# A change to a kernel

A Trainium2 kernel in Tile. Each change is traced through the code before it is run; then its result is given, and at the end why.

## The inputs

From the reference program:

~~~python
D_MODEL = 1024
BATCH = 1
SEQ = 256
DEPTH = 1
GRID_W = 64
N_MEM = 256
EPS = 1e-6
ATT_HEADS = 8
ATT_KV_HEADS = 2
ATT_HEAD_DIM = 64
ATT_WIDTH = ATT_HEADS * ATT_HEAD_DIM
KV_WIDTH = ATT_KV_HEADS * ATT_HEAD_DIM
ROPE_THETA = 10000.0
Q_BLOCK = 128
SGU_GROUPS = 4
SGU_WIDTH = 512
SGU_GROUP_CH = SGU_WIDTH // SGU_GROUPS
SGU_CHUNK = 128
IN_COLS = ATT_WIDTH + 2 * KV_WIDTH + 2 * SGU_WIDTH + 2 * D_MODEL
X_HEADS = 4
X_HEAD_DIM = 128
X_WIDTH = X_HEADS * X_HEAD_DIM
N_GROUPS = 4
EXPERTS_PER_GROUP = 4
N_EXPERTS = N_GROUPS * EXPERTS_PER_GROUP
TOP_K = 2
D_EXPERT = 512
DEPTH_2 = 2
N_MIXERS = 4
HEADS_PER_GROUP = 4
GROUP_WIDTH = D_MODEL // N_MIXERS
HD = GROUP_WIDTH // HEADS_PER_GROUP
MIX_WIDTH = N_MIXERS * GROUP_WIDTH
NSA_HEADS = HEADS_PER_GROUP
NSA_CMP_LEN = 32
NSA_CMP_STRIDE = 16
NSA_CMP_HIDDEN = 4 * HD
NSA_SEL_LEN = 64
NSA_TOPK = 16
NSA_WINDOW = 512
DIFF_HEADS = HEADS_PER_GROUP
DIFF_QK_DIM = HD // 2
DIFF_V_DIM = HD
GLA_HEADS = HEADS_PER_GROUP
HG_DK = HD
def setup_inputs(seed=0):
    out = dict(first_inputs(seed))
    for name, value in second_inputs(seed + 1).items():
        if name != "x":
            out[name + "_2"] = value
    return out
def setup_inputs(seed=0):
    import zlib
    import numpy as np
    out = dict(_drawn_inputs(seed))
    spreads = {}
    factors = {'nsa_qk_gain_2': 3.591,
     'diff_qk_gain_2': 3.562,
     'gla_norm_2': 2.947,
     'hgrn_norm_2': 3.634,
     'ple_norm_2': 19.249,
     'diff_lambda_2': 2.776,
     'diff_norm_2': 4.055}
    for name, (base, spread) in spreads.items():
        noise = np.random.default_rng([zlib.crc32(name.encode()), seed]).standard_normal(out[name].shape)
        drawn = base * np.exp(spread * noise) if base else spread * noise
        out[name] = __import__('jax').numpy.asarray(drawn.astype(out[name].dtype))
    for name, factor in factors.items():
        out[name] = (out[name] * factor).astype(out[name].dtype)
    return out
~~~

## The kernel

This version passes the check below. Parts that the changes do not touch are left out, as marked.

~~~python
# ... lines 1 to 5 stand in the diff
from concourse import mybir
from concourse._compat import with_exitstack
F32 = mybir.dt.float32
F32R = mybir.dt.float32r
I32 = mybir.dt.int32
U32 = mybir.dt.uint32
AF = mybir.ActivationFunctionType
# ... lines 13 to 15 left out
S = 256
# ... lines 17 to 27 left out
def _constants():
# ... lines 29 to 31 left out
    c["ident"] = np.eye(128, dtype=f)
    c["fold"] = np.eye(64, dtype=f)[r % 64]
# ... lines 34 to 51 left out
    sg = np.stack([-ss, ss], -1).reshape(S, 64)
    c["sin"] = sg.reshape(2, 128, 64).transpose(1, 0, 2).reshape(128, 128)
# ... lines 54 to 81 left out
def _layout(i):
# ... lines 83 to 105 left out
    gu = np.stack([i["w_gate"][0], i["w_up"][0]], 1).reshape(16, 2, 2, 4, 128, 512)
    a["w_gu1"] = gu.transpose(0, 1, 2, 4, 3, 5)
    a["w_d1"] = i["w_down"][0].reshape(16, 4, 128, 2, 512).transpose(0, 3, 2, 1, 4)
# ... lines 109 to 134 left out
    gu = np.stack([i["moe_w_gate_2"][0], i["moe_w_up_2"][0]], 1).reshape(8, 2, 2, 4, 128, 7, 512)
    a["w_gu2"] = gu.transpose(0, 5, 1, 2, 4, 3, 6)
    a["w_d2"] = i["moe_w_down_2"][0].reshape(8, 7, 2, 2, 128, D).transpose(0, 1, 2, 4, 3, 5)
    a["lb"] = i["hgrn_lb_logits_2"].reshape(1, 512)
    return {k: np.ascontiguousarray(v) for k, v in a.items()}
class _Prog:
    def __init__(self, ctx, tc, io, dump):
        self.tc, self.nc, self.io, self.dump_to = tc, tc.nc, io, dump
# ... lines 143 to 149 stand in the diff
        self.psC = pool("psC", 2, space=PSUM)
        self.consts = self.cp.tile([128, _CW], F32, name="consts")
        nc.sync.dma_start(self.consts, io["consts"])
# ... lines 153 to 168 stand in the diff
        return self.consts[:, o:o + w]
    def dump(self, name, ap):
        if self.dump_to and name in self.dump_to:
            self.nc.sync.dma_start(self.io["dump_" + name], ap)
    def t8(self, name, dt=F32):
        return self.sp.tile([128, 2048], dt, name=name, tag="t8", bufs=self.counts["t8"])
    def t4(self, name, shape, dt=F32):
        return self.tn("t4", name, shape, dt)
    def tn(self, tag, name, shape, dt=F32):
        return self.sp.tile(shape, dt, name=name, tag=tag, bufs=self.counts[tag])
    def bank(self, pool, name):
# ... lines 180 to 186 stand in the diff
        nc = self.nc
        wh = self.hlp.tile([128, 2048], F32R, name="wh")
        wl = self.hlp.tile([128, 2048], F32R, name="wl")
        nc.scalar.copy(wh[:, :cols], w[:, :cols])
        nc.vector.tensor_tensor(wl[:, :cols], w[:, :cols], wh[:, :cols].bitcast(F32), op=ALU.subtract)
        return wh, wl
    def weights(self, ap, kt):
        w = self.load(ap.rearrange("p k c -> p (k c)"))
        return tuple(t.rearrange("p (k c) -> p k c", k=kt) for t in self.split(w))
    def mm3(self, out, lhs, rhs, first, last):
        nc = self.nc
        nc.tensor.matmul(out, lhs[0], rhs[1], start=first, stop=False)
        nc.tensor.matmul(out, lhs[1], rhs[0], start=False, stop=False)
        nc.tensor.matmul(out, lhs[0], rhs[0], start=False, stop=last)
    def proj_t(self, out, w, m, xt, kt):
        for k in range(kt):
            self.mm3(out, [t[:, k, m * 128:(m + 1) * 128] for t in w], [t[:, k, :] for t in xt], k == 0, k == kt - 1)
    def proj(self, out, w, xt, t, kt):
        for k in range(kt):
            self.mm3(out, [a[:, k, t * 128:(t + 1) * 128] for a in xt], [a[:, k, :] for a in w], k == 0, k == kt - 1)
# ... lines 207 to 221 left out
    def rms_scale(self, x):
# ... lines 223 to 228 left out
        xs = self.t8("xs").rearrange("p (t d) -> p t d", t=2)
# ... lines 230 to 232 left out
    def split_evac(self, hi, lo, src, scale=None):
        nc = self.nc
        if scale is None:
            nc.scalar.copy(hi, src)
            nc.vector.tensor_tensor(lo, src, hi.bitcast(F32), op=ALU.subtract)
        else:
            nc.scalar.activation(hi, src, AF.Identity, scale=scale)
            nc.vector.scalar_tensor_tensor(lo, src, scale, hi.bitcast(F32), op0=ALU.mult, op1=ALU.subtract)
    def transposed(self, xs, gain, pool=None):
        nc = self.nc
        hi = self.t8("xth", F32R).rearrange("p (k t) -> p k t", k=8)
        lo = self.t8("xtl", F32R).rearrange("p (k t) -> p k t", k=8)
        pool = pool or self.psC
        for k2 in range(4):
            ps = self.bank(pool, "ps_tr").rearrange("p (k t) -> p k t", k=2)
            for k in range(2):
                for t in range(2):
                    nc.tensor.transpose(ps[:, k, t * 128:(t + 1) * 128],
                                        xs[:, t, (2 * k2 + k) * 128:(2 * k2 + k + 1) * 128], self.ident)
            for k in range(2):
                kk = 2 * k2 + k
                self.split_evac(hi[:, kk], lo[:, kk], ps[:, k], gain[:, kk:kk + 1])
# ... lines 255 to 257 left out
    def mixer1(self):
        nc, io = self.nc, self.io
        rows = self.t8("rows1")
# ... lines 261 to 268 left out
        for g in range(2):
            w = self.weights(w_in[g], 8)
            ps = self.bank(self.psA, "ps_u").rearrange("p (m t) -> p m t", m=2)
# ... lines 272 to 274 left out
        for g in range(2):
            w = self.weights(w_in[2 + g], 8)
            ps = self.bank(self.psA, "ps_v").rearrange("p (t c) -> p t c", t=2)
# ... lines 278 to 282 left out
        for g in range(3):
            w = self.weights(w_in[4 + g], 8)
            ps = self.bank(self.psA, "ps_q").rearrange("p (t c) -> p t c", t=2)
# ... lines 286 to 295 left out
        for t in range(2):
            st = self.sp.tile([128, 6], F32, name="bnst")
# ... lines 298 to 305 left out
        for n, g in (("q", "g_q"), ("k", "g_k")):
            gr = row(g)
            ct = self.sp.tile([128, 2, 64], F32, name="cos_" + n, bufs=1)
            st = self.sp.tile([128, 2, 64], F32, name="sin_" + n, bufs=1)
# ... lines 310 to 324 left out
        for t in range(2):
            sq = self.sp.tile([128, 10, 64], F32, name="sq")
            for n, h0, h1 in (("q", 0, 8), ("k", 8, 10)):
                ct, st = tab[n]
# ... lines 329 to 339 left out
        ps = self.bank(self.psC, "ps_k").rearrange("p (k t) -> p k t", k=2)
# ... lines 341 to 351 left out
        o_h = self.t4("o_h", [128, 4, 256], F32R)
        o_l = self.t4("o_l", [128, 4, 256], F32R)
# ... lines 354 to 393 left out
        for g in range(2):
            wa = self.weights(io["w_att"][g], 4)
            ws = self.weights(io["w_sgu"][g], 4)
            for m in range(4):
# ... lines 398 to 405 left out
                nc.vector.scalar_tensor_tensor(m_l[:, mm], tmp[:, 0], 0.5, m_h[:, mm].bitcast(F32),
                                               op0=ALU.mult, op1=ALU.subtract)
        for g in range(4):
            w = self.weights(io["w_out"][g], 8)
            ps = self.bank(self.psA, "ps_r").rearrange("p (t c) -> p t c", t=2)
# ... lines 411 to 415 left out
    def attend(self, sc, kts, scale):
# ... lines 417 to 429 left out
        ps = self.bank(self.psB, "ps_p").rearrange("p (k t) -> p k t", k=2)
        for t in range(2):
            for k in range(kts):
                nc.tensor.transpose(ps[:, k, t * 128:(t + 1) * 128], pr[:, t, k * 128:(k + 1) * 128], self.ident)
        p_t = self.sp.tile([128, 2, 256], F32, name="p_t", bufs=3)
        nc.scalar.copy(p_t, ps)
        return p_t
    def cross_kv(self):
        nc, io = self.nc, self.io
        mem = self.t8("mem").rearrange("p (t d) -> p t d", t=2)
# ... lines 440 to 443 left out
        for g in range(2):
            w = self.weights(io["w_ckv"][g], 8)
            ps = self.bank(self.psA, "ps_ck").rearrange("p (m t) -> p m t", m=2)
            for m in range(2):
                self.proj_t(ps[:, m], w, m, mt, 8)
            nc.scalar.copy(self.ck_t[:, 2 * g:2 * g + 2], ps)
        for g in range(2):
            w = self.weights(io["w_ckv"][2 + g], 8)
            ps = self.bank(self.psA, "ps_cv").rearrange("p (t c) -> p t c", t=2)
            for t in range(2):
                self.proj(ps[:, t], w, mt, t, 8)
            nc.scalar.copy(self.cv[:, :, g * 256:(g + 1) * 256], ps)
    def cross(self):
        nc, io = self.nc, self.io
        xt = self.transposed(self.rms_scale(self.x), self.gcols[:, 1])
        q_t = self.t4("q_t", [128, 4, 256])
        for g in range(2):
            w = self.weights(io["w_cq"][g], 8)
            ps = self.bank(self.psA, "ps_cq").rearrange("p (m t) -> p m t", m=2)
            for m in range(2):
                self.proj_t(ps[:, m], w, m, xt, 8)
            nc.scalar.copy(q_t[:, 2 * g:2 * g + 2], ps)
        o_h = self.t4("o_h", [128, 4, 256], F32R)
        o_l = self.t4("o_l", [128, 4, 256], F32R)
        for h in range(4):
            sc = self.bank(self.psB, "ps_s").rearrange("p (t k) -> p t k", t=2)
# ... lines 470 to 472 left out
            ps_o = self.bank(self.psC, "ps_o")
            for kt in range(2):
                nc.tensor.matmul(ps_o[:, :256], self.cv[:, kt, h * 128:(h + 1) * 128], p_t[:, kt], start=kt == 0, stop=kt == 1)
            self.split_evac(o_h[:, h], o_l[:, h], ps_o[:, :256])
        for g in range(2):
            w = self.weights(io["w_co"][g], 4)
            for t in range(2):
                ps = self.bank(self.psA, "ps_co")
                self.proj(ps, w, (o_h, o_l), t, 4)
# ... lines 482 to 484 left out
    def logits(self, xs, gain, w_r, n):
# ... lines 486 to 488 left out
        xt = self.sp.tile([128, 8, 256], F32, name="x_t", tag="t8", bufs=self.counts["t8"])
        for k2 in range(4):
            ps = self.bank(self.psC, "ps_tr").rearrange("p (k t) -> p k t", k=2)
            for k in range(2):
                for t in range(2):
                    nc.tensor.transpose(ps[:, k, t * 128:(t + 1) * 128],
                                        xs[:, t, (2 * k2 + k) * 128:(2 * k2 + k + 1) * 128], self.ident)
            nc.scalar.activation(xt[:, 2 * k2], ps[:, 0], AF.Identity, scale=gain[:, 2 * k2:2 * k2 + 1])
            nc.vector.tensor_scalar(xt[:, 2 * k2 + 1], ps[:, 1], gain[:, 2 * k2 + 1:2 * k2 + 2], None, op0=ALU.mult)
        ps = self.bank(self.psC, "ps_lg")[:, :2 * n].rearrange("p (t n) -> p t n", t=2)
        for t in range(2):
            for k in range(8):
                nc.tensor.matmul(ps[:, t], xt[:, k, t * 128:(t + 1) * 128], wr[:, k], start=k == 0, stop=k == 7)
# ... lines 502 to 507 stand in the diff
        oh = self.small(name + "_oh", 2, n)
        nc.vector.tensor_reduce(m, v, axis=AX.X, op=ALU.max)
        nc.vector.tensor_tensor(oh, v, m[:, :, None].to_broadcast([128, 2, n]), op=ALU.is_equal)
        nc.vector.tensor_tensor(oh, oh, tie[:, None, :].to_broadcast([128, 2, n]), op=ALU.mult)
        nc.vector.tensor_reduce(km, oh, axis=AX.X, op=ALU.max)
        nc.vector.tensor_tensor(oh, oh, km[:, :, None].to_broadcast([128, 2, n]), op=ALU.is_equal)
        return m, oh
    def top2(self, v, n, tie):
# ... lines 516 to 521 left out
        nc.vector.tensor_tensor(ex, m2, m1, op=ALU.subtract)
# ... lines 523 to 532 left out
    def ranks(self, mask, n):
        nc = self.nc
        ps = self.bank(self.psC, "ps_rk")[:, :2 * n].rearrange("p (t n) -> p t n", t=2)
# ... lines 536 to 541 left out
    def split_rows(self, xs):
# ... lines 543 to 545 left out
        for t in range(2):
            nc.scalar.copy(h[:, t], xs[:, t])
            nc.vector.tensor_tensor(l[:, t], xs[:, t], h[:, t].bitcast(F32), op=ALU.subtract)
        return h, l
    def overflow_flag(self, mask, n, rows):
        nc = self.nc
        ps = self.bank(self.psC, "ps_ct")[:, :n]
# ... lines 553 to 555 left out
        nc.vector.tensor_reduce(m, ps, axis=AX.X, op=ALU.max)
# ... lines 557 to 559 left out
    def overflow(self, flag, parts, gain, comb, rk, n, rows, nf, gu, down):
        nc, tc = self.nc, self.tc
        over = self.small("over", 2, n)
        nc.vector.scalar_tensor_tensor(over, rk, rows - 1000.5, comb, op0=ALU.is_gt, op1=ALU.mult)
        some = nc.values_load(flag[0:1, 0:1])
        with tc.If(some > 0):
            idr = self.sp.tile([128, 128], F32R, name="idr", bufs=1)
            nc.vector.tensor_copy(idr, self.ident)
            xt = self.sp.tile([128, 8, 256], F32, name="xo", tag="t8", bufs=self.counts["t8"])
            for k in range(8):
                ps = self.bank(self.psC, "ps_xo")[:, :256]
                for t in range(2):
                    for h in range(2):
                        nc.tensor.matmul(ps[:, t * 128:(t + 1) * 128], parts[h][:, t, k * 128:(k + 1) * 128], idr,
                                         start=h == 0, stop=h == 1)
                nc.scalar.activation(xt[:, k], ps, AF.Identity, scale=gain[:, k:k + 1])
            ov = nc.dram_tensor(f"over{n}", (n, 128, 2), F32, kind="Internal").ap()
            for t in range(2):
                nc.sync.dma_start(ov[:, :, t].rearrange("n p -> p n"), over[:, t])
            with tc.For_i(0, n, 1) as e:
                oc = self.sp.tile([128, 2], F32, name="oc")
                nc.sync.dma_start(oc, ov[bass.ds(e, 1)].rearrange("o p t -> (o p) t"))
                y = [self.bank(self.psA, "ps_oy") for _ in range(4)]
# ... lines 583 to 588 stand in the diff
                            for k in range(8):
# ... lines 590 to 596 stand in the diff
                        nc.vector.tensor_tensor(ht[:, sl], ht[:, sl], acc[1][m], op=ALU.mult)
                    for c in range(2):
                        w = self.load(down(e, f, c))
                        for q, k, h, r in self.down_parts(w, nf, c):
                            for t in range(2):
                                nc.tensor.matmul(y[2 * t + h], ht[:, k, t * 128:(t + 1) * 128], r,
                                                 start=f == 0 and k == 0, stop=f == nf - 1 and k == 3)
                for t in range(2):
                    for c in range(2):
                        xo = self.x[:, t, c * 512:(c + 1) * 512]
                        nc.vector.scalar_tensor_tensor(xo, y[2 * t + c], oc[:, t:t + 1], xo, op0=ALU.mult, op1=ALU.add)
# ... lines 608 to 611 left out
    def moe1(self):
        nc, io = self.nc, self.io
        gain = self.gcols[:, 3]
# ... lines 615 to 617 left out
        ps = self.logits(xs, gain, io["w_r1"], 20)
        lg = self.small("lg", 2, 20)
        nc.vector.tensor_tensor(lg, ps, br[:, None, :].to_broadcast([128, 2, 20]), op=ALU.add)
        parts = self.split_rows(xs)
        gm, sel = self.first_max("grp", lg[:, :, :4], 4, self.c("tie4"))
        ge, gv = self.small("ge", 2, 4), self.small("gv", 2)
        nc.vector.tensor_tensor(ge, lg[:, :, :4], gm[:, :, None].to_broadcast([128, 2, 4]), op=ALU.subtract)
# ... lines 625 to 631 left out
        es = self.small("es", 2, 4)
        nc.vector.tensor_reduce(es, full.rearrange("p t g e -> p t e g"), axis=AX.X, op=ALU.add)
        w4, m4 = self.top2(es, 4, self.c("tie4"))
        nc.vector.tensor_tensor(w4, w4, gv[:, :, None].to_broadcast([128, 2, 4]), op=ALU.mult)
        comb, mask = self.small("comb", 2, 16), self.small("mask", 2, 16)
        for o, a in ((comb, w4), (mask, m4)):
            nc.vector.tensor_tensor(o.rearrange("p t (g e) -> p t g e", g=4), a[:, :, None, :].to_broadcast(sh), selb,
                                    op=ALU.mult)
        rk = self.ranks(mask, 16)
        flag = self.overflow_flag(mask, 16, 64)
# ... lines 642 to 704 stand in the diff
                nc.vector.tensor_tensor(xs, xs, y[2 * t + c], op=ALU.add)
        self.overflow(flag, parts, gain, comb, rk, 16, 64, 1,
                      lambda e, f, a, c: io["w_gu1"][bass.ds(e, 1), a, c].rearrange("o p k c -> (o p) (k c)"),
                      lambda e, f, c: io["w_d1"][bass.ds(e, 1), c].rearrange("o p k c -> (o p) (k c)"))
        self.dump("x3", self.x)
    def final_norm1(self):
        nc = self.nc
        g = self.t8("g_final")
# ... lines 713 to 726 left out
    def mixer2(self, l):
        nc, io = self.nc, self.io
# ... lines 729 to 741 left out
        def rows_of(g, name):
            w = self.weights(w_in[g], 8)
            ps = self.bank(self.psA, name).rearrange("p (t c) -> p t c", t=2)
# ... lines 745 to 747 left out
        def cols_of(g, name):
            w = self.weights(w_in[g], 8)
            ps = self.bank(self.psA, name).rearrange("p (m t) -> p m t", m=2)
# ... lines 751 to 754 left out
        ps = rows_of(0, "ps_rf")
        nc.scalar.copy(zz[:, :, :256], ps)
        w = tuple(a[:, :1248].rearrange("p (k c) -> p k c", k=8)
                  for a in self.split(self.load(io[f"w_sm_{l}"].rearrange("p k c -> p (k c)"), 1248), 1248))
        ps = self.bank(self.psA, "ps_sm").rearrange("p (m t) -> p m t", m=2)
        self.proj_t(ps[:, 0], w, 0, xt, 8)
        for k in range(8):
            self.mm3(ps[:28, 1], [a[:, k, 128:156] for a in w], [a[:, k, :] for a in xt], k == 0, k == 7)
        k2 = self.tn("t2", "k2", [128, 2, 256])
        for j in range(2):
            nc.vector.tensor_copy(k2[:64, j], ps[64 * j:64 * j + 64, 0])
            nc.scalar.copy(k2[64:, j, :255], ps[64 * j:64 * j + 64, 0, 1:])
        sm = self.sp.tile([28, 256], F32, name="sm", bufs=1)
        nc.vector.tensor_copy(sm, ps[:28, 1])
        ps = self.bank(self.psC, "ps_y")
# ... lines 770 to 772 left out
        ps2 = self.bank(self.psC, "ps_ng")
        for t in range(2):
            nc.tensor.transpose(ps2[:, t * 32:t * 32 + 28], sm[:, t * 128:(t + 1) * 128], self.ident[:28, :28])
# ... lines 776 to 786 left out
        if l == 1:
# ... lines 788 to 791 left out
            nc.vector.tensor_tensor(lbt, lbt, lbm[:, 0, None, :].to_broadcast([128, 2, 256]), op=ALU.subtract)
# ... lines 793 to 797 left out
            nc.vector.tensor_tensor(lbm[:, 0], lbm[:, 0], lbt[:, 0], op=ALU.subtract)
# ... lines 799 to 816 left out
        ps = cols_of(1, "ps_gqk")
        nc.scalar.mul(qt[:, 2], ps[:, 0], 32 ** -0.5)
        nc.scalar.copy(kt[:, 2], ps[:, 1])
        ps = cols_of(2, "ps_rq")
        nc.scalar.copy(qt[:, :2], ps)
        ps = self.bank(self.psC, "ps_kh").rearrange("p (c t) -> p c t", c=2)
# ... lines 823 to 835 left out
        ps = rows_of(3, "ps_nq")
        nc.scalar.copy(qn[:, :, :256], ps)
        ps = rows_of(4, "ps_nk")
# ... lines 839 to 865 left out
        ps = turned(lambda c, t: qn[:, t, c * 128:(c + 1) * 128], "ps_nqt")
        nc.scalar.activation(q_t, ps, AF.Identity, scale=gc[:, 0:1])
        ps = turned(lambda c, t: kk[:, t, c].rearrange("p a d -> p (a d)"), "ps_nkt")
# ... lines 869 to 989 left out
        nc, io = self.nc, self.io
        ps = self.bank(self.psC, "ps_ch")[:15].rearrange("p (j c) -> p j c", j=2)
# ... lines 992 to 1007 left out
        nc.scalar.activation(hid, ps, AF.Tanh, scale=0.5)
        nc.vector.scalar_tensor_tensor(hid, hid, 1.0, ps, op0=ALU.add, op1=ALU.mult)
        ps = self.bank(self.psC, "ps_cht")[:, :64].rearrange("p (j c n) -> p j c n", j=2, c=2)
# ... lines 1011 to 1019 left out
        ps = self.bank(self.psC, "ps_cc")
# ... lines 1021 to 1032 left out
        ps = self.bank(self.psC, "ps_kct")
# ... lines 1034 to 1066 left out
        ps = self.bank(self.psC, "ps_pc")
# ... lines 1068 to 1113 left out
    def diff(self, l, q_t, k_t, dv, lam, oall):
# ... lines 1115 to 1127 left out
        for h in range(4):
# ... lines 1129 to 1131 left out
            for c in range(2):
                g = 2 * h + c
                u, r = g // 4, slice(32 * (g % 4), 32 * (g % 4) + 32)
                sc = self.bank(self.psB, "ps_ds")
# ... lines 1136 to 1141 left out
                for t in range(2):
                    sl = slice(t * 128, t * 128 + 128 * (t + 1))
# ... lines 1144 to 1147 left out
                prs.append(pr)
            nc.vector.reciprocal(sm, sm)
            nc.vector.tensor_scalar(sm[:, 2:], sm[:, 2:], nlam, None, op0=ALU.mult)
            for t in range(2):
                sl = slice(t * 128, t * 128 + 128 * (t + 1))
# ... lines 1153 to 1155 left out
            ps = self.bank(self.psB, "ps_dp").rearrange("p (n t) -> p n t", n=4)
            for n in range(3):
                nc.tensor.transpose(ps[:, n], prs[0][:, n * 128:(n + 1) * 128], self.ident)
            pt = self.sp.tile([128, 3, 128], F32, name="dpt", tag="pt")
            nc.any.tensor_copy(pt, ps[:, :3])
            vs = slice(h * 64, h * 64 + 64)
            nc.tensor.matmul(ps_o[:, 0, h], pt[:, 0], dv[:, 0, vs], start=True, stop=True)
            nc.tensor.matmul(ps_o[:, 1, h], pt[:, 1], dv[:, 0, vs], start=True, stop=False)
            nc.tensor.matmul(ps_o[:, 1, h], pt[:, 2], dv[:, 1, vs], start=False, stop=True)
        nc.scalar.copy(oall[:, :, :256], ps_o.rearrange("p t h d -> p t (h d)"))
    def ple_rows(self, l):
        nc, io = self.nc, self.io
# ... lines 1168 to 1171 left out
        nc.scalar.copy(ph, p)
        nc.vector.tensor_tensor(pl, p, ph.bitcast(F32), op=ALU.subtract)
        pp = self.sp.tile([128, 2, D], F32, name="pp", bufs=1)
        w = self.weights(io[f"w_pp_{l}"], 2)
        for t in range(2):
            for c in range(2):
                ps = self.bank(self.psB, "ps_pp")
                for k in range(2):
                    self.mm3(ps, [a[:, k, t * 128:(t + 1) * 128] for a in (ph, pl)],
                             [a[:, k, c * 512:(c + 1) * 512] for a in w], k == 0, k == 1)
                nc.scalar.copy(pp[:, t, c * 512:(c + 1) * 512], ps)
        return pp
    def ple(self, l, pp):
        nc, io = self.nc, self.io
        xt = self.transposed(self.rms_scale(self.x), self.gcols[:, 6 + 3 * l])
        for g in range(4):
            w = self.weights(io[f"w_ple_{l}"][g], 8)
            ps = self.bank(self.psA, "ps_pl").rearrange("p (t c) -> p t c", t=2)
            for t in range(2):
                self.proj(ps[:, t], w, xt, t, 8)
            sl = slice(g * 256, (g + 1) * 256)
# ... lines 1193 to 1197 left out
    def ffn(self):
        nc, io = self.nc, self.io
        xt = self.transposed(self.rms_scale(self.x), self.gcols[:, 5])
        y = [self.bank(self.psA, "ps_fy") for _ in range(4)]
        for j in range(14):
            wg = self.weights(io["w_fg"][j], 8)
            wu = self.weights(io["w_fu"][j], 8)
            hh = self.sp.tile([128, 2, 256], F32R, name="ffh")
            hl = self.sp.tile([128, 2, 256], F32R, name="ffl")
            for m in range(2):
                ps = self.bank(self.psB, "ps_fg").rearrange("p (a t) -> p a t", a=2)
                self.proj_t(ps[:, 0], wg, m, xt, 8)
                self.proj_t(ps[:, 1], wu, m, xt, 8)
                sg = self.sp.tile([128, 256], F32, name="ffs")
                nc.scalar.activation(sg, ps[:, 0], AF.Silu)
                nc.vector.tensor_tensor(sg, sg, ps[:, 1], op=ALU.mult)
                nc.scalar.copy(hh[:, m], sg)
                nc.vector.tensor_tensor(hl[:, m], sg, hh[:, m].bitcast(F32), op=ALU.subtract)
            wd = self.weights(io["w_fd"][j], 2)
            for k in range(2):
                for t in range(2):
                    for c in range(2):
                        self.mm3(y[2 * t + c], [a[:, k, t * 128:(t + 1) * 128] for a in (hh, hl)],
# ... lines 1221 to 1226 left out
    def moe2(self):
        nc, io = self.nc, self.io
        gain = self.gcols[:, 8]
        xs = self.rms_scale(self.x)
        ps = self.logits(xs, gain, io["w_r2"], 8)
        lg = self.small("lg", 2, 8)
        nc.vector.tensor_copy(lg, ps)
        parts = self.split_rows(xs)
# ... lines 1235 to 1293 stand in the diff
        self.dump("h1b", self.x)
@with_exitstack
def tile_two_blocks(ctx, tc, io, out, dump=None, start=None):
    p = _Prog(ctx, tc, io, dump)
    mix2 = dict(t8=5, t4=3, t3=7, t2=6)
    def block1():
        with p.phase("mix1", 3, t8=5, t4=8):
# ... lines 1301 to 1303 left out
        with p.phase("moe1", 3, t8=2):
            p.moe1()
    def layer0():
        with p.phase("mix2_0", 2, **mix2):
            if not start:
                p.final_norm1()
            p.mixer2(0)
        with p.phase("ffn", 4, t8=3):
            p.ffn()
            p.ple(0, p.ple_rows(0))
# ... lines 1314 to 1320 stand in the diff
    for f in (block1, layer0, layer1):
        if not start or f.__name__ == start:
            f()
    p.nc.sync.dma_start(out, p.x)
def kernel(**inputs):
    import concourse.bacc as _bacc
    import concourse.tile as _tile
    from concourse.bass_utils import run_bass_kernel_spmd as _run
    nc = _bacc.Bacc("TRN2", target_bir_lowering=False, num_devices=1)
    arrays, io = {}, {}
    for name, a in _layout({k: np.asarray(v) for k, v in inputs.items()}).items():
# ... lines 1332 to 1338 stand in the diff
~~~

## The check

Each version is built for the chip and then run in the instruction-level simulator with its race detector on. The run must end, and the outputs must be finite and agree with the reference within bounds. A version can fail by a data race, a semaphore race, a deadlock, NaN or inf, wrong values, a read of memory that it has not written, or a refusal by the build. The simulator fills memory that was never written with NaN and refuses most reads of bytes that still belong to an earlier tile. Tile gives a tile its slot at its first write; tiles of one tag take their slots in the order in which the code first writes them, while other ready work may be reordered; a deadlock over slots is found when the kernel is built. The race detector takes semaphore waits and drains, with what follows from them, as order. Queue order serves between TensorE's matmuls and transposes, except in the row-tile case below; on another engine it does not order a compute instruction's write after an earlier compute instruction's read, whatever the distance. It also counts as data races, when nothing orders them, two engines on one PSUM bank and 32-partition quadrant, reads included; two matmuls from different row tiles of one tiling mode into one bank and quadrant; and two Pool instructions in which different Q7 cores both read or both write the same 16 partitions, the cores being counted from each operand's start partition. A wait on an engine's compute instruction covers its earlier compute instructions. Most reads of SBUF or PSUM bytes last written under another tensor's name are refused, padding included.

## Change 1, to the kernel above

~~~diff
--- before.py
+++ after.py
@@ -1,5 +1,6 @@
 import math
 from contextlib import ExitStack, contextmanager
+from functools import partial
 import numpy as np
 import concourse.bass as bass
 import concourse.tile as tile
@@ -143,7 +144,8 @@
         nc = tc.nc
         pool = lambda name, bufs, **k: ctx.enter_context(tc.tile_pool(name=name, bufs=bufs, **k))
         self.cp = pool("cp", 1)
-        self.rawp = pool("raw", 4)
+        self.raws = [pool("raw", 4)] * 4
+        self.turn_of = 0
         self.sp = None
         self.psA = pool("psA", 4, space=PSUM)
         self.psB = pool("psB", 2, space=PSUM)
@@ -153,16 +155,24 @@
         self.ident = self.c("ident")
         self.x = self.cp.tile([128, 2, D], F32, name="xres")
         nc.sync.dma_start(self.x, io["x"])
+        self.side = []
         self.gcols = self.cp.tile([128, 10, 8], F32, name="gcols")
         nc.sync.dma_start(self.gcols, io["gcols"].rearrange("p (n k) -> p n k", k=8))
         self.neghalf = self.cp.tile([128, 8], F32, name="neghalf")
         nc.vector.memset(self.neghalf, -0.5)
         self.junk = self.cp.tile([128, D], mybir.dt.bfloat16, name="junk")
     @contextmanager
-    def phase(self, name, hl, **counts):
+    def phase(self, name, hl, raw=0, **counts):
         self.counts = counts
-        with self.tc.tile_pool(name=name + "_w", bufs=hl) as self.hlp, self.tc.tile_pool(name=name, bufs=2) as self.sp:
+        with ExitStack() as ctx:
+            pool = lambda n, bufs: ctx.enter_context(self.tc.tile_pool(name=name + n, bufs=bufs))
+            self.hlp, self.sp = pool("_w", hl), pool("", 2)
+            first = self.raws
+            if raw:
+                self.raws = first + [pool("_r", raw)] * raw
+            self.turn_of = 0
             yield
+            self.raws = first
         self.sp = None
     def c(self, name):
         o, w = _COFF[name]
@@ -180,7 +190,8 @@
         return pool.tile([128, 512], F32, name=name, tag=pool.name)
     def load(self, ap, cols=2048):
         nc = self.nc
-        w = self.rawp.tile([128, 2048], F32, name="raw")
+        w = self.raws[self.turn_of % len(self.raws)].tile([128, 2048], F32, name="raw")
+        self.turn_of += 1
         nc.sync.dma_start(w[:, :cols], ap)
         return w
     def split(self, w, cols=2048):
@@ -502,6 +513,10 @@
         return ps
     def small(self, name, *shape):
         return self.sp.tile([128, *shape], F32, name=name, bufs=1)
+    def fill(self, n=1):
+        for _ in range(n):
+            if self.side:
+                self.side.pop(0)()
     def first_max(self, name, v, n, tie):
         nc = self.nc
         m, km = self.small(name + "_m", 2), self.small(name + "_k", 2)
@@ -583,6 +598,7 @@
                 for f in range(nf):
                     acc = []
                     for a, pool in ((0, self.psB), (1, self.psC)):
+                        self.turn_of = 0
                         w = [self.load(gu(e, f, a, c)).rearrange("p (k c) -> p k c", k=4) for c in range(2)]
                         pss = [self.bank(pool, "ps_og").rearrange("p (m t) -> p m t", m=2) for _ in range(2)]
                         for m in range(4):
@@ -590,7 +606,7 @@
                                 nc.tensor.matmul(pss[m // 2][:, m % 2], w[k // 4][:, k % 4, m * 128:(m + 1) * 128], xt[:, k],
                                                  start=k == 0, stop=k == 7)
                         acc.append(pss)
-                    ht = self.sp.tile([128, 4, 256], F32, name="hto", bufs=1)
+                    ht = self.t8("hto")[:, :1024].rearrange("p (k t) -> p k t", k=4)
                     for m in range(2):
                         sl = slice(2 * m, 2 * m + 2)
                         nc.scalar.activation(ht[:, sl], acc[0][m], AF.Silu)
@@ -642,63 +658,100 @@
         self.dump("comb", comb)
         y = [self.bank(self.psA, "ps_y") for _ in range(4)]
         fold = self.c("fold")
-        for g in range(4):
+        st = {}
+        def places(g):
             oh = self.sp.tile([128, 2, 4, 2, 64], F32R, name="oh")
             for t in range(2):
                 nc.vector.tensor_tensor(oh[:, t], self.c("slots")[:, None, None, :64].to_broadcast([128, 4, 2, 64]),
                                         rk[:, t, 4 * g:4 * g + 4, None, None].to_broadcast([128, 4, 2, 64]), op=ALU.is_equal)
-            xe = self.sp.tile([128, 8, 4, 2, 64], F32R, name="xe")
-            for k in range(8):
-                ps = self.bank(self.psC, "ps_ga")[:, :256].rearrange("p (e s) -> p e s", e=4)
-                for n, (t, h) in enumerate((t, h) for t in range(2) for h in range(2)):
-                    nc.tensor.matmul(ps, parts[h][:, t, k * 128:(k + 1) * 128], oh[:, t, :, 0], start=n == 0, stop=n == 3)
-                self.split_evac(xe[:, k, :, 0], xe[:, k, :, 1], ps, gain[:, k:k + 1])
-            for e4 in range(4):
-                e = 4 * g + e4
-                ps = self.bank(self.psC, "ps_oh")
-                for t in range(2):
-                    nc.tensor.transpose(ps[:, t * 128:(t + 1) * 128], oh[:, t, e4].bitcast(F32), self.ident)
-                for t in range(2):
-                    nc.tensor.matmul(ps[:, 256:257], oh[:, t, e4].bitcast(F32), comb[:, t, e:e + 1], start=t == 0, stop=t == 1)
-                oht = self.sp.tile([128, 256], F32R, name="oht")
-                cw = self.sp.tile([128, 1], F32, name="cw")
-                nc.scalar.copy(oht, ps[:, :256])
-                nc.scalar.copy(cw, ps[:, 256:257])
-                gu_t = []
-                for a in range(2):
-                    ps = self.bank(self.psB, "ps_gu")
-                    for c in range(2):
-                        wh, wl = self.weights(io["w_gu1"][e, a, c], 4)
-                        for k in range(4):
-                            for n, w in enumerate((wh, wl)):
-                                nc.tensor.matmul(ps, xe[:, 4 * c + k, e4], w[:, k], start=c + k + n == 0,
-                                                 stop=c == 1 and k == 3 and n == 1)
-                    sb = self.sp.tile([128, 512], F32, name="gu_sb")
-                    nc.any.tensor_copy(sb, ps)
-                    pt = self.bank(self.psC, "ps_gt")[:, :256].rearrange("p (f s) -> p f s", f=4)
-                    for f in range(4):
-                        nc.tensor.matmul(pt[:, f], sb[:, f * 128:(f + 1) * 128], fold, start=True, stop=True)
-                    gu_t.append(pt)
-                    if a == 0:
-                        sg = self.sp.tile([128, 4, 64], F32, name="sg")
-                        nc.scalar.activation(sg, pt, AF.Silu)
-                nc.vector.tensor_tensor(sg, sg, gu_t[1], op=ALU.mult)
-                ht = self.sp.tile([128, 4, 2, 64], F32R, name="ht")
-                nc.scalar.copy(ht[:, :, 0], sg)
-                nc.vector.tensor_tensor(ht[:, :, 1], sg, ht[:, :, 0].bitcast(F32), op=ALU.subtract)
-                for c in range(2):
-                    wh, wl = self.weights(io["w_d1"][e, c], 4)
-                    ps = self.bank(self.psC, "ps_d")
-                    for k in range(4):
-                        for n, w in enumerate((wh, wl)):
-                            nc.tensor.matmul(ps, ht[:, k], w[:, k], start=k + n == 0, stop=k == 3 and n == 1)
-                    o_h = self.sp.tile([128, 512], F32R, name="oe_h")
-                    o_l = self.sp.tile([128, 512], F32R, name="oe_l")
-                    self.split_evac(o_h, o_l, ps, cw)
-                    for t in range(2):
-                        for n, o in enumerate((o_h, o_l)):
-                            nc.tensor.matmul(y[2 * t + c], oht[:, t * 128:(t + 1) * 128], o, start=e + n == 0,
-                                             stop=e == 15 and n == 1)
+            st["oh", g] = oh
+            st["xe", g] = self.sp.tile([128, 8, 4, 2, 64], F32R, name="xe")
+        def gather(g, k):
+            oh, xe = st["oh", g], st["xe", g]
+            ps = self.bank(self.psC, "ps_ga")[:, :256].rearrange("p (e s) -> p e s", e=4)
+            for n, (t, h) in enumerate((t, h) for t in range(2) for h in range(2)):
+                nc.tensor.matmul(ps, parts[h][:, t, k * 128:(k + 1) * 128], oh[:, t, :, 0], start=n == 0, stop=n == 3)
+            self.split_evac(xe[:, k, :, 0], xe[:, k, :, 1], ps, gain[:, k:k + 1])
+        def turn(e):
+            oh = st["oh", e // 4]
+            ps = self.bank(self.psC, "ps_oh")
+            for t in range(2):
+                nc.tensor.transpose(ps[:, t * 128:(t + 1) * 128], oh[:, t, e % 4].bitcast(F32), self.ident)
+            for t in range(2):
+                nc.tensor.matmul(ps[:, 256:257], oh[:, t, e % 4].bitcast(F32), comb[:, t, e:e + 1], start=t == 0, stop=t == 1)
+            oht = self.sp.tile([128, 256], F32R, name="oht", bufs=4)
+            cw = self.sp.tile([128, 1], F32, name="cw", bufs=4)
+            nc.scalar.copy(oht, ps[:, :256])
+            nc.scalar.copy(cw, ps[:, 256:257])
+            st["oht", e] = oht, cw
+        def up(e, a):
+            xe = st["xe", e // 4]
+            ps = self.bank(self.psB, "ps_gu")
+            for c in range(2):
+                w = self.weights(io["w_gu1"][e, a, c], 4)
+                for k in range(4):
+                    for n in range(2):
+                        nc.tensor.matmul(ps, xe[:, 4 * c + k, e % 4], w[n][:, k], start=c + k + n == 0,
+                                         stop=c == 1 and k == 3 and n == 1)
+                self.fill()
+            sb = self.sp.tile([128, 512], F32, name="gu_sb", bufs=3)
+            if a:
+                nc.vector.tensor_copy(sb, ps)
+            else:
+                nc.scalar.copy(sb, ps)
+            st["gu", e, a] = sb
+        def hidden(e):
+            pt = self.bank(self.psC, "ps_gt").rearrange("p (a f s) -> p a f s", a=2, f=4)
+            for a in range(2):
+                for f in range(4):
+                    nc.tensor.matmul(pt[:, a, f], st["gu", e, a][:, f * 128:(f + 1) * 128], fold, start=True, stop=True)
+            sg = self.sp.tile([128, 4, 64], F32, name="sg")
+            nc.scalar.activation(sg, pt[:, 0], AF.Silu)
+            nc.vector.tensor_tensor(sg, sg, pt[:, 1], op=ALU.mult)
+            ht = self.sp.tile([128, 4, 2, 64], F32R, name="ht")
+            nc.scalar.copy(ht[:, :, 0], sg)
+            nc.vector.tensor_tensor(ht[:, :, 1], sg, ht[:, :, 0].bitcast(F32), op=ALU.subtract)
+            st["ht", e] = ht
+        def down(e):
+            ht = st["ht", e]
+            for c in range(2):
+                w = self.weights(io["w_d1"][e, c], 4)
+                ps = self.bank(self.psC, "ps_d")
+                for k in range(4):
+                    for n in range(2):
+                        nc.tensor.matmul(ps, ht[:, k], w[n][:, k], start=k + n == 0, stop=k == 3 and n == 1)
+                o = [self.sp.tile([128, 512], F32R, name="oe" + n, bufs=3) for n in "hl"]
+                self.split_evac(o[0], o[1], ps, st["oht", e][1])
+                st["o", e, c] = o
+        def scatter(e):
+            for c in range(2):
+                for t in range(2):
+                    for n in range(2):
+                        nc.tensor.matmul(y[2 * t + c], st["oht", e][0][:, t * 128:(t + 1) * 128], st["o", e, c][n],
+                                         start=e + n == 0, stop=e == 15 and n == 1)
+        places(0)
+        for k in range(8):
+            gather(0, k)
+        for e in range(18):
+            if e % 4 == 3:
+                self.fill(99)
+            if e < 16:
+                up(e, 0)
+            if 0 < e < 17:
+                hidden(e - 1)
+            if e < 16:
+                up(e, 1)
+                self.side.append(partial(turn, e))
+                if e == 15:
+                    self.fill(99)
+                if e < 12:
+                    if e % 4 == 0:
+                        places(e // 4 + 1)
+                    self.side += [partial(gather, e // 4 + 1, k) for k in range(8) if k // 3 == e % 4]
+            if e > 1:
+                scatter(e - 2)
+            if 0 < e < 17:
+                down(e - 1)
         for t in range(2):
             for c in range(2):
                 xs = self.x[:, t, c * 512:(c + 1) * 512]
@@ -1235,59 +1288,89 @@
         comb, mask = self.top2(lg, 8, self.c("tie8"))
         rk = self.ranks(mask, 8)
         flag = self.overflow_flag(mask, 8, 128)
-        for g in range(4):
+        st = {}
+        def places(g):
             oh = self.sp.tile([128, 2, 2, 128], F32R, name="oh")
             nc.vector.tensor_tensor(oh, self.c("slots")[:, None, None, :].to_broadcast([128, 2, 2, 128]),
                                     rk[:, :, 2 * g:2 * g + 2, None].to_broadcast([128, 2, 2, 128]), op=ALU.is_equal)
-            xe = [self.sp.tile([128, 8, 256], F32R, name="xe" + n) for n in "hl"]
-            for k in range(8):
-                ps = self.bank(self.psC, "ps_ga")[:, :256]
-                for n, (t, h) in enumerate((t, h) for t in range(2) for h in range(2)):
-                    nc.tensor.matmul(ps, parts[h][:, t, k * 128:(k + 1) * 128], oh[:, t].rearrange("p e s -> p (e s)"),
-                                     start=n == 0, stop=n == 3)
-                self.split_evac(xe[0][:, k], xe[1][:, k], ps, gain[:, k:k + 1])
-            for e2 in range(2):
-                e = 2 * g + e2
-                es = slice(e2 * 128, e2 * 128 + 128)
-                ps = self.bank(self.psC, "ps_oh")
-                for t in range(2):
-                    nc.tensor.transpose(ps[:, t * 128:(t + 1) * 128], oh[:, t, e2].bitcast(F32), self.ident)
-                oht = self.sp.tile([128, 256], F32R, name="oht")
-                nc.scalar.copy(oht, ps[:, :256])
-                yd = [self.bank(self.psB, "ps_yd") for _ in range(2)]
-                for f in range(7):
-                    gu = []
-                    for a in range(2):
-                        ps = self.bank(self.psA, "ps_gu")
-                        for c in range(2):
-                            w = self.weights(io["w_gu2"][e, f, a, c], 4)
-                            for k in range(4):
-                                self.mm3(ps, [p[:, 4 * c + k, es] for p in xe], [p[:, k] for p in w], c + k == 0,
-                                         c == 1 and k == 3)
-                        gu.append(ps)
-                    h = self.sp.tile([128, 512], F32, name="he")
-                    nc.scalar.activation(h, gu[0], AF.Silu)
-                    nc.vector.tensor_tensor(h, h, gu[1], op=ALU.mult)
-                    ps = self.bank(self.psC, "ps_ht")
+            st["oh", g] = oh
+            st["xe", g] = [self.t8("xe" + n, F32R).rearrange("p (k s) -> p k s", k=8) for n in "hl"]
+        def gather(g, k):
+            oh, xe = st["oh", g], st["xe", g]
+            ps = self.bank(self.psC, "ps_ga")[:, :256]
+            for n, (t, h) in enumerate((t, h) for t in range(2) for h in range(2)):
+                nc.tensor.matmul(ps, parts[h][:, t, k * 128:(k + 1) * 128], oh[:, t].rearrange("p e s -> p (e s)"),
+                                 start=n == 0, stop=n == 3)
+            self.split_evac(xe[0][:, k], xe[1][:, k], ps, gain[:, k:k + 1])
+        def turn(e):
+            ps = self.bank(self.psC, "ps_oh")
+            for t in range(2):
+                nc.tensor.transpose(ps[:, t * 128:(t + 1) * 128], st["oh", e // 2][:, t, e % 2].bitcast(F32), self.ident)
+            oht = self.sp.tile([128, 256], F32R, name="oht")
+            nc.scalar.copy(oht, ps[:, :256])
+            st["oht", e] = oht
+        def up(e, f):
+            xe = st["xe", e // 2]
+            es = slice(e % 2 * 128, e % 2 * 128 + 128)
+            gu = []
+            for a in range(2):
+                ps = self.bank(self.psA, "ps_gu")
+                for c in range(2):
+                    w = self.weights(io["w_gu2"][e, f, a, c], 4)
                     for k in range(4):
-                        nc.tensor.transpose(ps[:, k * 128:(k + 1) * 128], h[:, k * 128:(k + 1) * 128], self.ident)
-                    ht = [self.sp.tile([128, 4, 128], F32R, name="ht" + n) for n in "hl"]
-                    self.split_evac(ht[0].rearrange("p k s -> p (k s)"), ht[1].rearrange("p k s -> p (k s)"), ps)
-                    for c in range(2):
-                        w = self.weights(io["w_d2"][e, f, c], 2)
-                        for k in range(2):
-                            for n in range(2):
-                                self.mm3(yd[n], [p[:, 2 * c + k] for p in ht], [p[:, k, n * 512:(n + 1) * 512] for p in w],
-                                         f + c + k == 0, f == 6 and c + k == 2)
+                        self.mm3(ps, [p[:, 4 * c + k, es] for p in xe], [p[:, k] for p in w], c + k == 0,
+                                 c == 1 and k == 3)
+                    self.fill()
+                gu.append(ps)
+            h = self.sp.tile([128, 512], F32, name="he")
+            nc.scalar.activation(h, gu[0], AF.Silu)
+            nc.vector.tensor_tensor(h, h, gu[1], op=ALU.mult)
+            st["h", e, f] = h
+        def down(e, f):
+            h = st["h", e, f]
+            if f == 0:
+                st["yd", e] = [self.bank(self.psB, "ps_yd") for _ in range(2)]
+            yd = st["yd", e]
+            ps = self.bank(self.psC, "ps_ht")
+            for k in range(4):
+                nc.tensor.transpose(ps[:, k * 128:(k + 1) * 128], h[:, k * 128:(k + 1) * 128], self.ident)
+            ht = [self.sp.tile([128, 4, 128], F32R, name="ht" + n) for n in "hl"]
+            self.split_evac(ht[0].rearrange("p k s -> p (k s)"), ht[1].rearrange("p k s -> p (k s)"), ps)
+            for c in range(2):
+                w = self.weights(io["w_d2"][e, f, c], 2)
+                for k in range(2):
+                    for n in range(2):
+                        self.mm3(yd[n], [p[:, 2 * c + k] for p in ht], [p[:, k, n * 512:(n + 1) * 512] for p in w],
+                                 f + c + k == 0, f == 6 and c + k == 2)
+            if f == 6:
+                st["o", e] = []
                 for c in range(2):
                     o = [self.sp.tile([128, 512], F32R, name="oe" + n) for n in "hl"]
                     self.split_evac(o[0], o[1], yd[c])
-                    for t in range(2):
-                        ps = self.bank(self.psC, "ps_sc")
-                        for n in range(2):
-                            nc.tensor.matmul(ps, oht[:, t * 128:(t + 1) * 128], o[n], start=n == 0, stop=n == 1)
-                        xo = self.x[:, t, c * 512:(c + 1) * 512]
-                        nc.vector.scalar_tensor_tensor(xo, ps, comb[:, t, e:e + 1], xo, op0=ALU.mult, op1=ALU.add)
+                    st["o", e].append(o)
+        def scatter(e, c, t):
+            ps = self.bank(self.psC, "ps_sc")
+            for n in range(2):
+                nc.tensor.matmul(ps, st["oht", e][:, t * 128:(t + 1) * 128], st["o", e][c][n], start=n == 0, stop=n == 1)
+            xo = self.x[:, t, c * 512:(c + 1) * 512]
+            nc.vector.scalar_tensor_tensor(xo, ps, comb[:, t, e:e + 1], xo, op0=ALU.mult, op1=ALU.add)
+        places(0)
+        for k in range(8):
+            gather(0, k)
+        for n in range(57):
+            e, f = divmod(n, 7)
+            if n < 56:
+                if f == 2:
+                    self.side.append(partial(turn, e))
+                if e % 2 == 1 and e < 7 and f == 3:
+                    places(e // 2 + 1)
+                    self.side += [partial(gather, e // 2 + 1, k) for k in range(8)]
+                up(e, f)
+            if n > 0:
+                down(*divmod(n - 1, 7))
+                if f == 0:
+                    self.side += [partial(scatter, e - 1, c, t) for c in range(2) for t in range(2)]
+        self.fill(99)
         self.overflow(flag, parts, gain, comb, rk, 8, 128, 7,
                       lambda e, f, a, c: io["w_gu2"][bass.ds(e, 1), f, a, c].rearrange("o p k c -> (o p) (k c)"),
                       lambda e, f, c: io["w_d2"][bass.ds(e, 1), f, c].rearrange("o p k c -> (o p) (k c)"))
@@ -1314,7 +1397,7 @@
     def layer1():
         with p.phase("mix2_1", 2, **mix2):
             p.mixer2(1)
-        with p.phase("moe2", 3, t8=2):
+        with p.phase("moe2", 3, raw=3, t8=4):
             p.moe2()
         with p.phase("ple1", 3, t8=3):
             p.ple(1, p.ple_rows(1))
@@ -1332,7 +1415,7 @@
         arrays[f"in_{name}"] = a
         io[name] = nc.dram_tensor(f"in_{name}", a.shape, mybir.dt.from_np(a.dtype), kind="ExternalInput").ap()
     out = nc.dram_tensor("out_0", (128, 2, D), F32, kind="ExternalOutput").ap()
-    with _tile.TileContext(nc) as tc:
+    with _tile.TileContext(nc, schedule_with_timeline_sim=True) as tc:
         tile_two_blocks(tc, io, out)
     r = _run(nc, [arrays], core_ids=[0])
     return r.results[0]["out_0"].transpose(1, 0, 2).reshape(1, S, D)
~~~

### Trace

1. Hunks in order.
- Import `partial`.
- `self.rawp` becomes `self.raws`, four references to one 4-buffer pool, plus `turn_of`.
- `self.side = []`.
- `phase` gains `raw` and an ExitStack.
- `load` picks its pool by turn.
- `fill` pops closures.
- `overflow` resets `turn_of` and moves `ht` from its own tag to tag t8.
- moe1 is pipelined. Tags are oh, xe, oht (4), cw (4), gu_sb (3), sg, ht, oeh/oel (3); banks are psA `y`, psB `ps_gu`, and psC for the rest.
- moe2 is pipelined, with xe now in tag t8.
- The moe2 phase gets `raw=3, t8=4`.
- TileContext gets `schedule_with_timeline_sim=True`.

2. Raw pools. In most phases `len(self.raws)` is 4, and all entries are the same pool, so behaviour is as with `rawp`. In moe2 the list has 7 entries: turns 0-3 go to raw (4 slots) and 4-6 to moe2_r (3 slots). Each raw tile is read by the two operations of `split` straight after its load, so no slot is held. On exit `self.raws = first` runs before the stack closes in reverse order.

3. Could the loop body in `overflow` use a pool inconsistently from trip to trip? `self.turn_of = 0` precedes each pair of gate/up loads, which take turns 0 and 1. The two down loads take 2 and 3. All sit in the first pool. The code is traced once inside `For_i`, and the reset makes the sequence fixed.

4. `ht = self.t8("hto")[:, :1024]` is 1024 fp32 viewed as 4 x 256. Activations into slices 0:2 and 2:4 cover all of it before the matmuls, so no stale bytes are read.
Are two t8 slots free in moe1, where the count is 2? `xo` holds one. Earlier t8 users are the scaled rows and `x_t`, finished by `split_rows` and the logits. Could `parts` be t8? With two slots, `l` would wait for `xs`, which its own subtraction still reads; the passing version would deadlock, so parts lie elsewhere. One slot remains for `hto`, with nf = 1. In moe2, four slots minus `xo` leave three for seven successive `hto` tiles.

5. moe1 closures, first trips. `places(0)` and gathers 0..7 run first.
- e=0: side is empty during `up`; afterwards side = turn(0), gather(1,0..2).
- e=1: `up(1,0)` fills twice: turn(0), gather 0. `up(1,1)` pops gathers 1, 2. Then turn(1), gathers 3-5 are pushed. `down(0)` needs `st["oht",0]`, which exists.
- e=2: turn(1), gathers 3, 4, 5 are popped; turn(2), gathers 6, 7 pushed. scatter(0), down(1).
- e=3: `fill(99)` drains turn(2), 6, 7. turn(3) is pushed; down(2) is satisfied.
- e=4: `up(4,0)` reads xe of group 1, complete, and its fill pops turn(3). `places(2)` comes after.

6. Middle and end. `places` runs at e=0, 4, 8 for groups 1, 2, 3. At e=12, turn(11) pops inside `up(12,0)`. e=13 and 14 pop turn(12) and turn(13). At e=15 the first drain gives turn(14), and the second, after the push, gives turn(15). e=16 does hidden(15), scatter(14), down(15); e=17 does scatter(15). No key is read before it is stored.

7. Do the moe1 slots cycle?
- oh (2): group 2's first write follows turn(3), the last read of group 0.
- xe (2): group 2's first gather follows up(3,1).
- gu_sb (3): before hidden(e-1) the live tiles are (e-1,0), (e-1,1), (e,0), exactly three; (e,1) is written after hidden.
- oeh/oel (3): scatter(e-2) precedes down(e-1), so at most two of each are required together.
- oht/cw (4): at e=15, 13, 14 and 15 are live, with 12 already scattered.
- ht (2) and sg (2) are written and consumed in one trip.
No wait cycle follows from this order.

8. PSUM in moe1. Gathers and turns interleave with the open `ps_gu` group, but they write psC banks while that group is in a psB bank. The `y` groups own four psA banks; for each, `start=e + n == 0` is true once and stop once at e=15. In `hidden`, eight matmuls with start and stop both set share one bank at disjoint 64-column ranges. The Trainium skill's PSUM page says `first_mm` clears bits, not data, and none of the eight accumulates, so the values stand. The bank is 2x4x64 = 512 fp32. ACT reads half 0; DVE reads half 1 only after `sg`, so their reads are ordered by a data dependency.

9. moe2 by hand. n=0,1: `up(0,0)`, `up(0,1)`, `down(0,0)`. At e=0, f=2 turn(0) is pushed and popped in `up(0,2)`. At e=1, f=3 `places(1)` is made and eight gathers pushed; `up(1,3)` pops four and `up(1,4)` four, before `up(2,0)` reads them. n=7: up(1,0), down(0,6), then four scatters of expert 0, popped in `up(1,1)`, ahead of turn(1) at f=2. n=56: divmod gives (8,0), up is skipped, down(7,6) runs, scatters are pushed and `fill(99)` drains them before `overflow`.

10. moe2 slots.
- t8 (4): group 0's pair beside the scaled rows and `x_t`; group 1's pair takes those two once freed; group 2's pair is written at e=3, after group 0's last up at e=1, f=6.
- he (2): h(n+1) needs the slot of h(n-1), read in down(n-1), earlier in code.
- yd (psB, 2): down(e,0) follows the evacuation in down(e-1,6).
- oe (2) and oht (2): scatter(e-1) completes in code before both turn(e) and down(e,6).
- psA takes two banks per step out of four.
Could `scatter` race on `self.x`? Each is a DVE read-modify-write that Tile tracks, and `overflow` comes later.

11. Engines and shapes. Copies out of `ps_gu` move from any-engine to ACT and DVE, both legal PSUM readers writing fp32 SBUF. xe as F32R in t8 is 8x256 = 2048 elements, matching. Tag t8 already carries F32R in `transposed`.

12. Space per partition. moe2 changes: +24 KiB raw, +16 t8, -32 old xe, -4 hto, so +4 KiB. The printed tags give raw 56, weights 48, t8 32, parts about 16, oh 4, oht 2, he 4, ht 8, oe 8, about 178, plus 10 for x and junk and the constants. moe1 grows by 2 oht, 2 gu_sb and 4 oe, less 4 hto, so +4 KiB, near 180 plus the same. The full total has left-out parts, but the SBUF page gives about 208 KiB usable, and the visible sum leaves room.

13. The scheduler flag alters ordering choices. Dependencies still come from tile accesses; the printed lines show nothing it could break, though its effect on slots is not visible.

14. Forecast: a pass is expected. The riskiest new access is the third `gu_sb` beside the two unread ones, closed by `hidden(e - 1)` standing before `up(e, 1)`. Next is `st["oht", e][1]` in `down`, closed by the fills in the following `up` and the drains at `e % 4 == 3` and `e == 15`. Remaining doubt lies in unseen space and the scheduler flag.

Verdict before the run: it passes the check (chance of passing: 86 in 100).

### Result

The version passed the check.

## Why change 1 passed

A near version read memory that it had not written, or went out of bounds:

~~~text
RuntimeError: Attempt to read data for sbuf tensor xe_2655 (id: 270) accessed memory that's potentially conflicting with
  - cv_136 (line 188, id: 19)
~~~

From that version to this one:

~~~diff
--- before.py
+++ after.py
@@ -734,4 +734,6 @@
             gather(0, k)
         for e in range(18):
+            if e % 4 == 3:
+                self.fill(99)
             if e < 16:
                 up(e, 0)
@@ -746,5 +748,5 @@
                     if e % 4 == 0:
                         places(e // 4 + 1)
-                    self.side += [partial(gather, e // 4 + 1, 2 * (e % 4) + k) for k in range(2)]
+                    self.side += [partial(gather, e // 4 + 1, k) for k in range(8) if k // 3 == e % 4]
             if e > 1:
                 scatter(e - 2)
~~~

The easiest break is `xe` of the next group, filled piecemeal from `self.side` while `up` pops one closure per weight slice. `k // 3 == e % 4` queues gathers 0-2, 3-5 and 6-7 at the first three experts. The last two are emitted by `self.fill(99)` at the fourth, before the next group's `up(e, 0)`.

The near version queued gathers 6 and 7 after `up(3, 1)`, behind turn(3). In `up(4, 0)`, slice c=0 reads columns 0-3 and its fill pops only turn(3). Slice c=1 then reads `xe[:, 4 * c + k, e % 4]` up to 7, with 6 and 7 unwritten. The message fits: `xe_2655` read bytes still belonging to `cv_136`; that group 1 is the one named is likely, not stated.

By count the new split alone suffices, since the four fills of expert 3 would pop turn(2), gather 6 and gather 7. The drain alone would not, as it stands before the old push (both not run). The deciding rule comes from the code and the stated check: Tile records accesses in the order the code emits them, so a later-emitted gather cannot feed an earlier read.

On a chip. No chip run of this version is shown, and a pass in the simulator leaves that open.

The trace in hindsight. Step 5 decided it: it ran the queue to e=3, found gathers 6 and 7 drained, and found group 1 complete before `up(4,0)`. Step 2 has one false sentence: not every raw tile is read by `split`. In `overflow` the tiles from `self.load` go straight to matmuls, and two gate or up slices are held at once; those and the two down slices fit the four slots of the first pool, so the verdict is unharmed. Recounting gives the same 7 raw turns, three live `gu_sb` tiles, +4 KiB in each expert phase, and sums of 178 and 180 KiB. Step 14 ranked `gu_sb` and `oht` as riskiest, while the near run broke on `xe`, which step 5 had closed. Step 4's placing of `parts`, step 12's total and step 13 rested on left-out lines or unseen builder behaviour. The result settles for the check that the space fits, the slots cycle and the scheduler flag does no harm.

To carry over. When work that fills a buffer is deferred to a queue drained inside the consumer's loop, count pushes and pops across each group boundary. Every write must be emitted before the first slice that reads it, including entries queued behind other work.
